# Expert 0's token gather reworked to produce the turned layout directly, with the router-phase order and the residual matmuls rearranged around it

A Trainium2 kernel in raw Bass, reviewed for correctness before it was run.

## The reference

~~~python
import jax, jax.numpy as jnp
from jax import lax
import numpy as np
D_MODEL = 1024
BATCH = 1
SEQ = 256
DEPTH = 1
HEAD_DIM = 64
ROT_DIM = HEAD_DIM // 4
ROPE_THETA = 500000.0
N_HEADS_A = 8
MOBA_BLOCK = 256
MOBA_TOPK = 3
MOBA_CHUNK = 64
DIL_PAIRS = ((128, 1), (512, 4), (2048, 16))
HEADS_PER_GROUP_B = 4
N_HEADS_B = HEADS_PER_GROUP_B * len(DIL_PAIRS)
WIDTH_A = N_HEADS_A * HEAD_DIM
WIDTH_B = N_HEADS_B * HEAD_DIM
WIDTH_B_OUT = HEADS_PER_GROUP_B * HEAD_DIM
IN_COLS = 3 * WIDTH_A + 3 * WIDTH_B + 2 * D_MODEL
N_EXPERTS = 32
TOP_K = 4
D_FF = D_MODEL
SWIGLU_LIMIT = 7.0
SWIGLU_ALPHA = 1.702
EXPERT_BLOCK = 128
NORM_EPS = 1e-5
kernel_name = "moba_dilated_gated_moe_hybrid"
def rmsnorm(x, g):
    xf = x.astype(jnp.float32)
    y = xf * lax.rsqrt(jnp.mean(xf * xf, axis=-1, keepdims=True) + NORM_EPS)
    return (y * g.astype(jnp.float32)).astype(x.dtype)
def partial_rope(x, pos):
    half = ROT_DIM // 2
    inv = jnp.float32(ROPE_THETA) ** (-jnp.arange(half, dtype=jnp.float32) / half)
    ang = pos.astype(jnp.float32)[:, None] * inv[None, :]
    cos = jnp.cos(ang)[None, :, None, :]
    sin = jnp.sin(ang)[None, :, None, :]
    xr = x[..., :ROT_DIM].astype(jnp.float32)
    x1, x2 = xr[..., :half], xr[..., half:]
    rot = jnp.concatenate([x1 * cos - x2 * sin, x2 * cos + x1 * sin], axis=-1).astype(x.dtype)
    return jnp.concatenate([rot, x[..., ROT_DIM:]], axis=-1)
def attend(s, mask, v, eq):
    s = jnp.where(mask, s, -jnp.inf)
    m = jnp.max(s, axis=-1, keepdims=True)
    m = jnp.where(jnp.isfinite(m), m, 0.0)
    p = jnp.exp(s - m)
    l = jnp.sum(p, axis=-1, keepdims=True)
    o = jnp.einsum(eq, p, v.astype(jnp.float32)) / jnp.maximum(l, 1.0)
    lse = jnp.where(l[..., 0] > 0, m[..., 0] + jnp.log(jnp.maximum(l[..., 0], 1.0)), -jnp.inf)
    return o, lse
def moba_attention(q, k, v):
    B_, S_, H, Dh = q.shape
    nb = -(-S_ // MOBA_BLOCK)
    S_p = nb * MOBA_BLOCK
    pad = ((0, 0), (0, S_p - S_), (0, 0), (0, 0))
    q, k, v = [jnp.pad(t, pad).transpose(0, 2, 1, 3) for t in (q, k, v)]
    scale = HEAD_DIM ** -0.5
    qb = q.reshape(B_, H, nb, MOBA_BLOCK, Dh)
    kb = k.reshape(B_, H, nb, MOBA_BLOCK, Dh)
    vb = v.reshape(B_, H, nb, MOBA_BLOCK, Dh)
    s_own = jnp.einsum('bhnqd,bhnkd->bhnqk', qb, kb).astype(jnp.float32) * scale
    causal = jnp.tril(jnp.ones((MOBA_BLOCK, MOBA_BLOCK), dtype=bool))
    o_own, lse_own = attend(s_own, causal, vb, 'bhnqk,bhnkd->bhnqd')
    o_own = o_own.reshape(B_, H, S_p, Dh)
    lse_own = lse_own.reshape(B_, H, S_p)
    k_mean = jnp.mean(kb.astype(jnp.float32), axis=3)
    gate = jnp.einsum('bhsd,bhnd->bhsn', q.astype(jnp.float32), k_mean)
    q_blk = jnp.arange(S_p) // MOBA_BLOCK
    past = jnp.arange(nb)[None, :] < q_blk[:, None]
    gate = jnp.where(past, gate, -jnp.inf)
    k_sel = min(MOBA_TOPK, nb)
    g_val, g_idx = lax.top_k(gate, k_sel)
    g_ok = jnp.isfinite(g_val)
    nc = S_p // MOBA_CHUNK
    def to_chunks(t):
        return jnp.moveaxis(t.reshape(B_, H, nc, MOBA_CHUNK, *t.shape[3:]), 2, 0)
    gather_blocks = jax.vmap(jax.vmap(lambda blocks, idx: blocks[idx]))
    def past_chunk(args):
        qc, ic, okc = args
        kg = gather_blocks(kb, ic).reshape(B_, H, MOBA_CHUNK, k_sel * MOBA_BLOCK, Dh)
        vg = gather_blocks(vb, ic).reshape(B_, H, MOBA_CHUNK, k_sel * MOBA_BLOCK, Dh)
        s = jnp.einsum('bhqd,bhqnd->bhqn', qc, kg).astype(jnp.float32) * scale
        mask = jnp.repeat(okc, MOBA_BLOCK, axis=-1)
        return attend(s, mask, vg, 'bhqn,bhqnd->bhqd')
    o_past, lse_past = lax.map(past_chunk, (to_chunks(q), to_chunks(g_idx), to_chunks(g_ok)))
    o_past = jnp.moveaxis(o_past, 0, 2).reshape(B_, H, S_p, Dh)
    lse_past = jnp.moveaxis(lse_past, 0, 2).reshape(B_, H, S_p)
    lse = jnp.logaddexp(lse_own, lse_past)
    o = o_own * jnp.exp(lse_own - lse)[..., None] + o_past * jnp.exp(lse_past - lse)[..., None]
    return o.transpose(0, 2, 1, 3)[:, :S_].reshape(B_, S_, H * Dh).astype(v.dtype)
def dilated_group(q, k, v, window, dilation):
    B_, S_, Hg, Dh = q.shape
    band = window // dilation
    span = dilation * band
    S_p = -(-S_ // span) * span
    L = S_p // dilation
    nb = L // band
    scale = HEAD_DIM ** -0.5
    def to_sub(t):
        t = jnp.pad(t, ((0, 0), (0, S_p - S_), (0, 0), (0, 0)))
        t = t.reshape(B_, L, dilation, Hg, Dh).transpose(0, 2, 3, 1, 4)
        return t.reshape(B_, dilation, Hg, nb, band, Dh)
    def with_prev(t):
        prev = jnp.pad(t, ((0, 0), (0, 0), (0, 0), (1, 0), (0, 0), (0, 0)))[:, :, :, :-1]
        return jnp.concatenate([prev, t], axis=4)
    qs, ks, vs = to_sub(q), to_sub(k), to_sub(v)
    kw, vw = with_prev(ks), with_prev(vs)
    s = jnp.einsum('brhnqd,brhnkd->brhnqk', qs, kw).astype(jnp.float32) * scale
    qi = jnp.arange(band)[:, None]
    kj = jnp.arange(2 * band)[None, :]
    dist = qi + band - kj
    in_band = (dist >= 0) & (dist <= band)
    no_prev = (jnp.arange(nb) == 0)[:, None, None] & (kj < band)[None]
    mask = in_band[None] & ~no_prev
    o, lse = attend(s, mask, vw, 'brhnqk,brhnkd->brhnqd')
    o = o.reshape(B_, dilation, Hg, L, Dh).transpose(0, 3, 1, 2, 4).reshape(B_, S_p, Hg, Dh)[:, :S_]
    lse = lse.reshape(B_, dilation, Hg, L).transpose(0, 3, 1, 2).reshape(B_, S_p, Hg)[:, :S_]
    return o, lse
def dilated_attention(q, k, v):
    B_, S_ = q.shape[:2]
    outs, lses = [], []
    for g, (win, dil) in enumerate(DIL_PAIRS):
        sl = slice(g * HEADS_PER_GROUP_B, (g + 1) * HEADS_PER_GROUP_B)
        o, l = dilated_group(q[:, :, sl], k[:, :, sl], v[:, :, sl], win, dil)
        outs.append(o)
        lses.append(l)
    o = jnp.stack(outs)
    wts = jax.nn.softmax(jnp.stack(lses), axis=0)
    out = jnp.sum(wts[..., None] * o, axis=0)
    return out.reshape(B_, S_, WIDTH_B_OUT).astype(v.dtype)
def moe_ffn(h, w_router, b_router, w_gate, b_gate, w_up, b_up, w_down, b_down):
    B_, S_, D = h.shape
    T = B_ * S_
    xt = h.reshape(T, D)
    logits = (xt @ w_router).astype(jnp.float32) + b_router.astype(jnp.float32)
    top_val, top_idx = lax.top_k(logits, TOP_K)
    probs = jax.nn.softmax(top_val, axis=-1)
    n_assign = T * TOP_K
    flat_e = top_idx.reshape(-1)
    flat_tok = jnp.repeat(jnp.arange(T, dtype=jnp.int32), TOP_K)
    flat_p = probs.reshape(-1)
    order = jnp.argsort(flat_e)
    e_sorted = flat_e[order]
    counts = jnp.bincount(flat_e, length=N_EXPERTS)
    padded = (counts + EXPERT_BLOCK - 1) // EXPERT_BLOCK * EXPERT_BLOCK
    start = jnp.cumsum(counts) - counts
    pend = jnp.cumsum(padded)
    pstart = pend - padded
    dest = pstart[e_sorted] + (jnp.arange(n_assign) - start[e_sorted])
    n_rows = -(-n_assign // EXPERT_BLOCK) * EXPERT_BLOCK + N_EXPERTS * EXPERT_BLOCK
    row_tok = jnp.zeros((n_rows,), jnp.int32).at[dest].set(flat_tok[order])
    row_p = jnp.zeros((n_rows,), jnp.float32).at[dest].set(flat_p[order])
    n_blk = n_rows // EXPERT_BLOCK
    blk_expert = jnp.minimum(jnp.searchsorted(pend, jnp.arange(n_blk) * EXPERT_BLOCK, side='right'),
                             N_EXPERTS - 1)
    x_rows = xt[row_tok].reshape(n_blk, EXPERT_BLOCK, D)
    def expert_block(args):
        xb, e = args
        g = xb @ w_gate[e] + b_gate[e]
        u = xb @ w_up[e] + b_up[e]
        g = jnp.minimum(g, SWIGLU_LIMIT)
        u = jnp.clip(u, -SWIGLU_LIMIT, SWIGLU_LIMIT)
        a = g * jax.nn.sigmoid(SWIGLU_ALPHA * g) * (u + 1.0)
        return a @ w_down[e] + b_down[e]
    y_rows = lax.map(expert_block, (x_rows, blk_expert)).reshape(n_rows, D)
    y = jax.ops.segment_sum(y_rows * row_p[:, None].astype(y_rows.dtype), row_tok, num_segments=T)
    return y.reshape(B_, S_, D).astype(h.dtype)
def setup_inputs(seed: int = 0) -> dict:
    key = jax.random.key(seed)
    ks = jax.random.split(key, 20)
    f32 = jnp.float32
    nrm = lambda k, shape, s: jax.random.normal(k, shape, f32) * s
    L, D, E, F = DEPTH, D_MODEL, N_EXPERTS, D_FF
    return {
        "x": nrm(ks[0], (BATCH, SEQ, D), 1.0),
        "ln_mix_g": 1.0 + nrm(ks[1], (L, D), 0.02),
        "w_in": nrm(ks[2], (L, D, IN_COLS), D ** -0.5),
        "b_gate_a": nrm(ks[3], (L, D), 0.02),
        "b_gate_b": nrm(ks[4], (L, D), 0.02),
        "w_o_a": nrm(ks[5], (L, WIDTH_A, D), WIDTH_A ** -0.5),
        "w_o_b": nrm(ks[6], (L, WIDTH_B_OUT, D), WIDTH_B_OUT ** -0.5),
        "w_out": nrm(ks[7], (L, D, D), D ** -0.5),
        "ln_ffn_g": 1.0 + nrm(ks[8], (L, D), 0.02),
        "w_router": nrm(ks[9], (L, D, E), D ** -0.5),
        "b_router": nrm(ks[10], (L, E), 0.01),
        "w_gate": nrm(ks[11], (L, E, D, F), D ** -0.5),
        "b_gate": nrm(ks[12], (L, E, F), 0.01),
        "w_up": nrm(ks[13], (L, E, D, F), D ** -0.5),
        "b_up": nrm(ks[14], (L, E, F), 0.01),
        "w_down": nrm(ks[15], (L, E, F, D), F ** -0.5),
        "b_down": nrm(ks[16], (L, E, D), 0.01),
        "ln_final_g": 1.0 + nrm(ks[17], (D,), 0.02),
    }
def reference(x, ln_mix_g, w_in, b_gate_a, b_gate_b, w_o_a, w_o_b, w_out, ln_ffn_g,
              w_router, b_router, w_gate, b_gate, w_up, b_up, w_down, b_down, ln_final_g):
    B_, S_, _ = x.shape
    pos = jnp.arange(S_)
    splits = [WIDTH_A, 2 * WIDTH_A, 3 * WIDTH_A,
              3 * WIDTH_A + WIDTH_B, 3 * WIDTH_A + 2 * WIDTH_B, 3 * WIDTH_A + 3 * WIDTH_B,
              3 * WIDTH_A + 3 * WIDTH_B + D_MODEL]
    for l in range(DEPTH):
        h = rmsnorm(x, ln_mix_g[l])
        proj = h @ w_in[l]
        qa, ka, va, qb, kb, vb, ga, gb = jnp.split(proj, splits, axis=-1)
        heads = lambda t, n: t.reshape(B_, S_, n, HEAD_DIM)
        qa = partial_rope(heads(qa, N_HEADS_A), pos)
        ka = partial_rope(heads(ka, N_HEADS_A), pos)
        qb = partial_rope(heads(qb, N_HEADS_B), pos)
        kb = partial_rope(heads(kb, N_HEADS_B), pos)
        o_a = moba_attention(qa, ka, heads(va, N_HEADS_A))
        o_b = dilated_attention(qb, kb, heads(vb, N_HEADS_B))
        mix = (jax.nn.sigmoid(ga + b_gate_a[l]) * (o_a @ w_o_a[l])
               + jax.nn.sigmoid(gb + b_gate_b[l]) * (o_b @ w_o_b[l]))
        x = x + mix @ w_out[l]
        h = rmsnorm(x, ln_ffn_g[l])
        x = x + moe_ffn(h, w_router[l], b_router[l], w_gate[l], b_gate[l], w_up[l], b_up[l],
                        w_down[l], b_down[l])
    return rmsnorm(x, ln_final_g)
_drawn_inputs = setup_inputs
def setup_inputs(seed=0):
    import zlib
    import numpy as np
    out = dict(_drawn_inputs(seed))
    spreads = {}
    factors = {'b_gate_a': 8.0,
     'b_gate_b': 21.472,
     'b_gate': 23.994,
     'b_up': 34.946,
     'b_down': 22.798,
     'ln_final_g': 23.799,
     'ln_mix_g': 2.675,
     'b_router': 3.093}
    for name, (base, spread) in spreads.items():
        noise = np.random.default_rng([zlib.crc32(name.encode()), seed]).standard_normal(out[name].shape)
        drawn = base * np.exp(spread * noise) if base else spread * noise
        out[name] = __import__('jax').numpy.asarray(drawn.astype(out[name].dtype))
    for name, factor in factors.items():
        out[name] = (out[name] * factor).astype(out[name].dtype)
    return out
~~~

## The kernel before

This version passed the check below.

Parts that the change does not touch are left out, as marked.

~~~python
from contextlib import ExitStack
import concourse.bass as bass
from concourse import mybir
P = 128
D = 1024
KT = D // P
SEQ = 256
NB = SEQ // P
HD = 64
HEADS_A = 8
HEADS_G = 4
DILATIONS = (1, 4, 16)
BAND = 128
NG = len(DILATIONS)
WIDTH_A = HEADS_A * HD
WIDTH_B = NG * HEADS_G * HD
QKV = 3 * WIDTH_A + 3 * WIDTH_B
ROT = 16
SCALE = HD ** -0.5
EPS = 1e-5
E = 32
TOP_K = 4
SLOTS = 64
MAX_OVER = SEQ * TOP_K // (SLOTS + 1)
PIECES = 6
RING = 10
RUN = 4
PARTS = 4
LAST = E - 2
ORDER = [(e, m, j) for e in range(LAST) for m in range(3) for j in range(2)]
ORDER += [(e, m, j) for e in (LAST, LAST + 1) for m in range(2) for j in range(2)]
ORDER += [(e, 2, j) for e in (LAST, LAST + 1) for j in range(2)]
FIRST = {(e, m): n for n, (e, m, j) in enumerate(ORDER) if j == 0}
FIVE = 5
TURNS = LAST // FIVE
PER_TURN = FIVE * PIECES // RING
LIMIT = 7.0
ALPHA = 1.702
FAR = 4096.0
HIDE = -1.0e30
# ... lines 41 to 44 left out
ALU = mybir.AluOpType
ACT = mybir.ActivationFunctionType
AX = mybir.AxisListType
CHUNK = 512
QK_CHUNKS = {0: 0, 1: 4, 3: 8, 4: 12, 5: 16}
V_CHUNKS = {2: (0, 512), 6: (512, 512), 7: (1024, 256)}
GATE_CHUNK0 = 8
N_CHUNKS = 12
CHUNK_COL = [0, 512, 1024, 1536, 2048, 2560, 3072, 3584, 3840, 4352, 4864, 5376]
QA, KA, QB, KB = 0, 4, 8, 14
C_ID, C_TRI, C_ONE, C_IOTA, C_EID, C_COS, C_SIN, C_PAIR, C_FAR, C_IOTF = 0, 128, 256, 384, 448, 449, 481, 513, 577, 705
N_CONST = 769
MASK_A = [(0, 128), (128, 256)]
MASK_B = [(384, 384), (768, 768)]
N_MASK = 1536
# ... lines 60 to 90 left out
def layer(nc, x, ln_mix_g, w_in, b_gate_a, b_gate_b, w_o_a, w_o_b, w_out, ln_ffn_g, w_router, b_router,
          w_gate, b_gate, w_up, b_up, w_down, b_down, ln_final_g, consts, masks, out):
    ctx = ExitStack()
    def sb(name, shape, dt=F32):
        return ctx.enter_context(nc.sbuf_tensor(name, shape, dt))
    def sem(name):
        return ctx.enter_context(nc.semaphore(name))
    with ctx:
# ... lines 99 to 160 left out
        y_out, g_fin = ring[0][:, 0:NB, :], ring[8][:, 0, :]
        def every_fourth(ap, r):
            return ap[:, :].rearrange("p (c r) -> p r c", r=RUN)[:, r, :]
        x_rows, g_act, sig = work[:, 1792:2304], v_tok[:, 1, 768:1280], attn[:, 24 * SEQ:26 * SEQ]
# ... lines 165 to 190 left out
        ps = ctx.enter_context(nc.psum_tensor("ps", [P, 8, 512], F32))
        G, U, X, DN, Y = 0, 1, 2, 3, 4
        PROJ = ((0, 1), (4, 5))
        MIX = (0, 1, 6, 7)
        PV = 7
        SCORES = ((3, 2), (5, 4), (3, 2), (5, 4), (3, 2), (3, 5), (3, 2), (3, 5))
        LATE = (5, 6, 7)
        COPIED_BEFORE = (0, 0, 2, 4, 6, 9, 11, 13)
# ... lines 199 to 231 left out
        pv_done, o_ready = sem("pv_done"), sem("o_ready")
        gate_done, gate_read = sem("gate_done"), sem("gate_read")
        gates_ready = sem("gates_ready")
        mix_step, mix_ready = sem("mix_step"), sem("mix_ready")
        res_ready = sem("res_ready")
        ld_bias, bias_hi_ready, bias_lo_ready = sem("ld_bias"), sem("bias_hi_ready"), sem("bias_lo_ready")
        logit_done, rt_step = sem("logit_done"), sem("rt_step")
        w_rt_ready, ht_dve, ht_act = sem("w_rt_ready"), sem("ht_dve"), sem("ht_act")
        rt_exp_in, rt_exp = sem("rt_exp_in"), sem("rt_exp")
        chosen_ready, prob_ready = sem("chosen_ready"), sem("prob_ready")
        pos0_done, pos_done, prob_turned, prob_t_ready = sem("pos0_done"), sem("pos_done"), sem("prob_turned"), sem("prob_t_ready")
        count_done, nov_ready, ostart_done, tab_ready, tab_done, over_ready = (
            sem("count_done"), sem("nov_ready"), sem("ostart_done"), sem("tab_ready"), sem("tab_done"), sem("over_ready"))
        pieces_used = sem("pieces_used")
        pick_ready = sem("pick_ready")
        first_sel = sem("first_sel")
        sel_ready, gathered, x_rows_ready = sem("sel_ready"), sem("gathered"), sem("x_rows_ready")
        xg_turned, xg_half, xg_ready = sem("xg_turned"), sem("xg_half"), sem("xg_ready")
        g_ready, sig_done, act_ready = sem("g_ready"), sem("sig_done"), sem("act_ready")
        sel_step, g_step, u_step, selp_step = sem("sel_step"), sem("g_step"), sem("u_step"), sem("selp_step")
        a_turned, a_t_ready, y_ready = sem("a_turned"), sem("a_t_ready"), sem("y_ready")
        selp_ready, sel_turned, sel_t_ready = sem("selp_ready"), sem("sel_turned"), sem("sel_t_ready")
        combined = sem("combined")
        y_gained, fin_act = sem("y_gained"), sem("fin_act")
        fin_step, fin_ready, stored = sem("fin_step"), sem("fin_ready"), sem("stored")
        x_v = x[0].rearrange("(b p) d -> b p d", p=P)
        out_v = out[0].rearrange("(b p) d -> b p d", p=P)
        win_v = w_in[0].rearrange("(k p) n -> p k n", p=P)
        row_v = [t[0].rearrange("(k p) -> k p", p=P) for t in (ln_mix_g, b_gate_a, b_gate_b)]
        expert_v = [t[0].rearrange("e (j p r) f -> e j p r f", p=P, r=RUN) for t in (w_gate, w_up, w_down)]
        row_order = (0, 1, 4, 2, 5, 3, 6, 7)
        split_at = {k: n for n, k in enumerate(row_order)}
        units = [("a", h, None) for h in range(HEADS_A)]
        units += [("b", 2 * q + j, b) for q in range(HEADS_G // 2) for b in range(NB) for j in range(2)]
        N_UNITS = len(units)
        def unit_rows(u):
            kind, h, b = units[u]
            if kind == "a":
                return [(0, 0, 128, MASK_A[0][0]), (1, 128, 256, MASK_A[1][0])]
            return [(b, 0, MASK_B[b][1], MASK_B[b][0])]
        def unit_blocks(u):
            kind, h, b = units[u]
            if kind == "a":
                return [(0, 0, 0, HD * h, True, True), (1, 128, 0, HD * h, True, False),
                        (1, 256, 1, HD * h, False, True)]
            last = NG * (b + 1) - 1
            return [(b, P * (g * (b + 1) + kb), kb, WIDTH_A + HD * (HEADS_G * g + h),
                     g == 0 and kb == 0, g * (b + 1) + kb == last) for g in range(NG) for kb in range(b + 1)]
        def unit_out(u):
            kind, h, b = units[u]
            return (h // 2 if kind == "a" else 4 + h // 2), h % 2
        def width(u):
            return len(unit_blocks(u)) * P
        def parts_after(u):
            return [(GATE_CHUNK0 + 1 + u // 4, q) for q in ((0,), (1,), (2, 3), ())[u % 4]]
        n_soft = [sum(len(unit_rows(v)) for v in range(u)) for u in range(N_UNITS + 1)]
        tile_end = [0, 1, 2, 3, 5, 7]
        block = ctx.enter_context(nc.Block())
        @block.sync
        def _(sp):
            sp.dma_start(xs[:, 0, :], x_v[0]).then_inc(ld_x[0], 16)
            def chunk(c):
                if c >= 4:
# ... lines 295 to 298 left out
            def piece(n, e):
                m, j = n % PIECES // 2, n % 2
                sp.dma_start(ring[n % RING][:], expert_v[m][e, j]).then_inc(ld_ring[n % RING], 16)
            sp.dma_start(xs[:, 1, :], x_v[1]).then_inc(ld_x[1], 16)
            sp.dma_start(cst[:, 0:P], consts[:, 0:P]).then_inc(ld_cst, 16)
            for q in range(PARTS):
# ... lines 305 to 402 left out
        def _(act):
# ... lines 404 to 421 left out
            act.wait_ge(ld_x[1], 16)
            act.activation(work[:, 1024:2048], xs[:, 1, :], ACT.Square, accum_out=stat[:, 1:2]).then_inc(sq_act, 1)
            for q in range(PARTS):
                act.wait_ge(ld_first[q], 16)
# ... lines 426 to 463 left out
            for u in range(N_UNITS):
# ... lines 465 to 478 left out
                evac_gate(u)
                while tiles_out < len(tile_end) and 2 * tile_end[tiles_out] + 2 <= u - 1:
                    evac_o(tiles_out)
                    tiles_out += 1
# ... lines 483 to 514 left out
            def square_residual(b, h):
                n = 2 * b + h
                act.wait_ge(res_ready, n + 1)
                if n:
                    act.wait_ge(sq_res, n)
                act.activation(work[:, 1792:2304], xs[:, b, 512 * h:512 * h + 512], ACT.Square, scale=D ** -0.5,
                               accum_out=stat[:, 44 + n:45 + n]).then_inc(sq_res, 1)
            def turned_residual(b, h):
                act.wait_ge(x_turned, 4 + 2 * b + h + 1)
                act.activation(h_t[:, 4 * h:4 * h + 4, P * b:P * b + P],
                               ps[:, 6 + h, :].rearrange("p (k t) -> p k t", t=P), ACT.Copy).then_inc(ht_act, 1)
            square_residual(0, 0)
            square_residual(0, 1)
            turned_residual(0, 1)
            square_residual(1, 0)
            square_residual(1, 1)
            turned_residual(1, 0)
            turned_residual(1, 1)
            for b in range(NB):
                act.wait_ge(rt_exp_in, b + 1)
                act.activation(top_e[:, 4 * b:4 * b + 4], top_v[:, 8 * b:8 * b + 4], ACT.Exp,
                               bias=stat[:, 30 + b:31 + b], accum_out=stat[:, 32 + b:33 + b]).then_inc(rt_exp, 1)
            def item_sigmoid(n):
                act.wait_ge(g_ready, n + 1)
                act.activation(sig, g_act, ACT.Sigmoid, scale=ALPHA).then_inc(sig_done, 1)
            def turned_selection(count, bank=DN, dst=sel_ts[0]):
                act.wait_ge(sel_turned, count)
                act.activation(dst, ps[:, bank, 0:SEQ], ACT.Copy).then_inc(sel_t_ready, 1)
            def gathered_out(n):
                act.wait_ge(gathered, n + 1)
                act.activation(x_rows, ps[:, X, :], ACT.Copy).then_inc(x_rows_ready, 1)
            def turned_activation(n, dst=a_t):
                act.wait_ge(a_turned, n + 1)
                act.activation(dst.rearrange("p (h j) c -> p j h c", h=2),
                               ps[:, G, :].rearrange("p (j h c) -> p j h c", h=2, c=SLOTS), ACT.Copy)\
                   .then_inc(a_t_ready, 1)
            def item_out(n, used):
                act.wait_ge(pieces_used, used)
                act.activation(y_bufs[0], ps[:, DN, :], ACT.Copy).then_inc(y_ready, 1)
            def expert(n):
                if n == 0:
                    act.wait_ge(prob_turned, 1)
                    act.activation(prob_t, ps[0:E, DN, 0:SEQ], ACT.Copy).then_inc(prob_t_ready, 1)
                item_sigmoid(n)
                if n:
                    gathered_out(n + 1)
                    turned_selection(n)
                turned_activation(n)
                if n == 0:
                    gathered_out(n + 1)
                item_out(n, n * PIECES + 6)
            def last_pair():
                item_sigmoid(LAST)
                gathered_out(LAST + 1)
                turned_selection(LAST)
                turned_activation(LAST)
                item_sigmoid(LAST + 1)
                turned_selection(LAST + 1, bank=X)
                turned_activation(LAST + 1, x_g)
                item_out(LAST, FIRST[LAST, 2] + 2)
                turned_selection(E, bank=X, dst=sel_ts[1])
                act.wait_ge(pieces_used, FIRST[LAST + 1, 2] + 2)
                act.activation(y_bufs[1][0:SLOTS], ps[0:SLOTS, U, :], ACT.Copy).then_inc(y_ready, 1)
            gathered_out(0)
            for n in range(LAST):
                expert(n)
            last_pair()
            act.wait_ge(over_ready, 1)
            count = act.value_load(over_i[0:1, 16:17], min_val=0, max_val=MAX_OVER)
            with act.If(count > 0):
                with act.Fori(0, count) as k:
                    n = k + E
                    gathered_out(n)
                    item_sigmoid(n)
                    turned_activation(n)
                    item_out(n, n * PIECES + 6)
                    turned_selection(n + 1)
            for b in range(NB):
                act.wait_ge(combined, (count + E) * 4 - (2 * NB - 2 - 2 * b))
# ... lines 594 to 596 left out
            act.wait_ge(y_gained, 1)
            act.activation(y_out[:, 0, 0:512], xs[:, 0, 0:512], ACT.Copy, scale=stat[:, 16:17]).then_inc(fin_act, 1)
            act.wait_ge(rstd_ready, 3 * NB)
            act.wait_ge(y_gained, 2)
            act.activation(y_out[:, 1, 512:1024], xs[:, 1, 512:1024], ACT.Copy, scale=stat[:, 17:18]).then_inc(fin_act, 1)
            act.wait_ge(fin_act, 2)
            act.dma_start(out_v[1][:, 512:1024], y_out[:, 1, 512:1024]).then_inc(stored, 16)
        @block.tensor
        def _(pe):
            def turn(out_ap, in_ap):
                n = in_ap.shape[0]
                return pe.transpose(out_ap, in_ap, ident[0:n, 0:n])
            pe.wait_ge(ld_cst, 16)
            pe.wait_ge(ld_mix, 16)
# ... lines 611 to 628 left out
            def lo_by_hi(c, b, bank, n, last=False):
                pe.wait_ge(h_lo_ready, 2 * (b + 1))
                for k in range(KT):
                    mm = pe.matmul(ps[:, bank, 0:n], h_lo[:, b, k, :], w_hi[:, c % 2, k, 0:n],
                                   start=False, stop=(last and k == KT - 1))
                return mm
            def hi_by_lo(c, b, bank, n, last=False):
                for k in range(KT):
                    if k % 2 == 0:
                        pe.wait_ge(lo_ready, PARTS * c + k // 2 + 1)
                    mm = pe.matmul(ps[:, bank, 0:n], h_hi[:, b, k, :], w_lo[:, c % 4, k, 0:n],
                                   start=False, stop=(last and k == KT - 1))
                return mm
            turn_input(0)
            turn_input(1)
# ... lines 644 to 797 left out
            def out_product(b, h, ks):
                bank = 2 + 2 * b + h
                cut, half = slice(P * b, P * b + P), slice(512 * h, 512 * h + 512)
                for k in ks:
                    if b == 0 and h == 0:
                        pe.wait_ge(mix_lo_ready, k + 1)
                        pe.wait_ge(wx_lo_ready, split_at[k] + 1)
# ... lines 805 to 807 left out
                    if k == KT - 1:
                        mm.then_inc(wout_done, 1)
                    elif k != row_order[6] and (b, h) == (1, 1):
                        mm.then_inc(row_used, 1)
            def turn_residual(b, h):
                pe.wait_ge(res_ready, 2 * b + h + 1)
                for k in range(4):
                    mm = turn(ps[:, 6 + h, P * k:P * k + P], every_fourth(xs[:, b, 512 * h:512 * h + 512], k))
                mm.then_inc(x_turned, 1)
            def logits_of(b, h):
# ... lines 818 to 824 left out
                if h:
                    mm.then_inc(logit_done, 1)
            def residual_in(b, h, start=False):
                pe.matmul(ps[:, Y + 2 * b + h, :], ident, xs[:, b, 512 * h:512 * h + 512], start=start, stop=False,
                          skip_group_check=True)
            def keep_busy(count):
                for _ in range(count):
                    pe.matmul(ps[:, Y + 3, :], bias_tab[:, 0, 0:P], bias_tab[:, 1, :], start=True, stop=True)
            for k in row_order[0:6]:
                for b in range(NB):
                    for h in range(2):
                        out_product(b, h, (k,))
            out_product(0, 0, row_order[6:])
            out_product(0, 1, row_order[6:])
            turn_residual(0, 0)
            out_product(1, 0, row_order[6:])
            turn_residual(0, 1)
            out_product(1, 1, row_order[6:])
            pe.wait_ge(w_rt_ready, 1)
            pe.wait_ge(bias_hi_ready, 2)
            pe.wait_ge(bias_lo_ready, 1)
            logits_of(0, 0)
            logits_of(0, 1)
            turn_residual(1, 0)
            turn_residual(1, 1)
            residual_in(0, 0, start=True)
            logits_of(1, 0)
            pe.wait_ge(chosen_ready, 1)
            pe.matmul(ps[:, DN, 0:E], tri_far, chosen[:, 0, :], start=True, stop=True).then_inc(pos0_done, 1)
            logits_of(1, 1)
            def gather_block(b):
                for h in range(2):
                    mm = pe.matmul(ps[SLOTS * h:SLOTS * h + SLOTS, X, :], sel[:, b, :],
                                   xs[:, b, 512 * h:512 * h + 512], start=(b == 0), stop=(b == NB - 1),
                                   skip_group_check=True)
                if b == NB - 1:
                    mm.then_inc(gathered, 1)
            def gather(n):
                pe.wait_ge(sel_ready, n)
                for b in range(NB):
                    gather_block(b)
            def down_biases(b):
                pe.wait_ge(ld_bdn, 16 * 4)
                for q in range(4):
                    at = SEQ * (q % 2)
                    pe.matmul(ps[:, Y + 2 * b + q // 2, at:at + SEQ], prob_t[:, P * b:P * b + P], b_dn[q],
                              start=False, stop=False, skip_group_check=True)
            pe.matmul(ps[:, G, E:2 * E], ones, chosen[:, 0, :], start=True, stop=False)
            pe.wait_ge(first_sel, 1)
            gather_block(0)
            residual_in(0, 1, start=True)
            pe.wait_ge(chosen_ready, 2)
            pe.matmul(ps[:, G, E:2 * E], tri_far, chosen[:, 1, :], start=False, stop=True).then_inc(pos_done, 1)
            keep_busy(2)
            def turn_rows(bank, rows_ap):
                for j in range(4):
                    mm = turn(ps[:, bank, P * j:P * j + P], every_fourth(rows_ap, j))
                return mm
            def turn_gathered(n):
                pe.wait_ge(x_rows_ready, n + 1)
                turn_rows(X, x_rows).then_inc(xg_turned, 1)
            def turn_activation(n):
                pe.wait_ge(act_ready, n + 1)
                turn_rows(G, a_rows).then_inc(a_turned, 1)
            def product(m, n, bank, lhs, at, landed, bias=True, between=None, first=False, opening=False):
                if bias:
                    if m == 0:
                        pe.wait_ge(pick_ready, n + 1)
                    pe.matmul(ps[:, bank, :], pick_bias[:], bias_tab[:, m, :], start=True, stop=False, skip_group_check=True)
                    if m == 0 and first:
                        pe.wait_ge(xg_half, 1)
                    elif m == 0:
                        pe.wait_ge(xg_ready, n + 1)
                for j in range(2):
                    final = at + j == E * PIECES - 1
                    starts = first_rows(at + j) if opening and at + j in ld_part else []
                    if not starts and not final and at + j not in halved:
                        pe.wait_ge(ld_ring[(at + j) % RING], landed((at + j) // RING))
                    if first and (m, j) == (0, 1):
                        pe.wait_ge(xg_ready, 1)
                    for r in range(RUN):
                        k = RUN * j + r
                        if starts and r == starts[-1]:
                            pe.wait_ge(ld_ring[(at + j) % RING], landed((at + j) // RING))
                        elif r in starts:
                            pe.wait_ge(ld_part[at + j][starts.index(r)], 16)
                        if final and r != 1:
                            pe.wait_ge(ld_last[max(r - 1, 0)], 16)
                        if at + j in halved and r % 2 == 0:
                            pe.wait_ge(halved[at + j][r // 2], 16)
                        for h in range(2):
                            mm = pe.matmul(ps[SLOTS * h:SLOTS * h + SLOTS, bank, :], lhs[:, k, :],
                                           ring[(at + j) % RING][:, r, 512 * h:512 * h + 512],
                                           start=(k == 0 and not bias), stop=(k == KT - 1), skip_group_check=True)
                        if opening and at + j < PIECES and r + 1 in first_rows(at + j + RING):
                            mm.then_inc(parts_used, 1)
                    mm.then_inc(pieces_used, 1)
                    if j == 0 and between is not None:
                        between()
            def turn_selection(count, bank=DN):
                if bank == DN:
                    pe.wait_ge(y_ready, count)
                pe.wait_ge(selp_ready, count)
                for b in range(NB):
                    mm = turn(ps[:, bank, P * b:P * b + P], sel_p[:, b, :])
                mm.then_inc(sel_turned, 1)
            def combine(count, bs=range(NB), first=False, last=0):
                pe.wait_ge(sel_t_ready, count)
                for b in bs:
                    for h in range(2):
                        rows_of = slice(SLOTS * h, SLOTS * h + SLOTS)
                        mm = pe.matmul(ps[:, Y + 2 * b + h, :], sel_ts[last][rows_of, P * b:P * b + P], y_bufs[last][rows_of, :],
                                       start=(first and b == 1), stop=False, skip_group_check=True)
                        mm.then_inc(combined, 1)
            pe.wait_ge(first_sel, 2)
            gather_block(1)
            for b in range(NB):
                mm = pe.matmul(ps[0:E, U, 0:1], chosen[:, b, :], ones[:, 0:1], start=(b == 0), stop=(b == NB - 1))
            mm.then_inc(count_done, 1)
            keep_busy(2)
            turn_gathered(0)
            keep_busy(1)
            def second_turned():
                turn_gathered(1)
            def five(t, first=False):
                def landed(rounds):
                    return (t * PER_TURN + (rounds + 1)) * 16
                for i in range(FIVE):
                    n = t * FIVE + i
                    opening = first and i == 0
                    product(0, n, G, x_g, i * PIECES, landed, first=opening, opening=first)
                    if opening:
                        pe.wait_ge(prob_ready, 2)
                        for b in range(NB):
                            mm = turn(ps[0:E, DN, P * b:P * b + P], prob[:, b, :])
                        mm.then_inc(prob_turned, 1)
                        pe.wait_ge(nov_ready, 1)
                        pe.matmul(ps[0:E, Y + 3, 0:1], tri[0:E, 0:E], tab[:, 32:33], start=True, stop=True).then_inc(ostart_done, 1)
                    if not opening:
                        gather(n + 1)
                        turn_selection(n)
                    product(1, n, U, x_g, i * PIECES + 2, landed, opening=first)
                    if opening:
                        pe.wait_ge(tab_ready, 1)
                        pe.matmul(ps[:, Y + 2, 0:33], ones[0:E, :], tab[:, 0:33], start=True, stop=True).then_inc(tab_done, 1)
                    if opening:
                        gather(n + 1)
                    else:
                        turn_gathered(n + 1)
                    if first and i == 1:
                        pe.wait_ge(over_ready, 1)
                    if not opening:
                        combine(n, first=(first and i == 1))
                    turn_activation(n)
                    if opening:
                        pe.wait_ge(prob_t_ready, 1)
                    pe.wait_ge(a_t_ready, n + 1)
                    product(2, n, DN, a_t, i * PIECES + 4, landed, bias=False, opening=first,
                            between=second_turned if opening else None)
                    if first and i == 3:
                        down_biases(0)
                        down_biases(1)
                    if first and i == 4:
                        residual_in(1, 0)
                        residual_in(1, 1)
            def landed_once(rounds):
                return 16 * (rounds + 1)
            def last_pair():
                def at(e, m):
                    return FIRST[e, m]
                product(0, LAST, G, x_g, at(LAST, 0), landed_once)
                gather(LAST + 1)
                turn_selection(LAST)
                product(1, LAST, U, x_g, at(LAST, 1), landed_once)
                turn_gathered(LAST + 1)
                combine(LAST)
                turn_activation(LAST)
                pe.wait_ge(a_t_ready, LAST + 1)
                product(0, LAST + 1, G, x_g, at(LAST + 1, 0), landed_once)
                turn_selection(LAST + 1, bank=X)
                product(1, LAST + 1, U, x_g, at(LAST + 1, 1), landed_once)
# ... lines 1006 to 1015 left out
                combine(LAST + 1, bs=(0,))
            five(0, first=True)
            with pe.Fori(1, TURNS) as t:
                five(t)
# ... lines 1020 to 1023 left out
            with pe.If(count > 0):
                with pe.Fori(0, count) as k:
                    n = k + E
                    def landed_over(rounds):
                        return (k + (rounds + 1)) * 16
                    gather(n)
                    turn_gathered(n)
                    product(0, n, G, x_g, E * PIECES, landed_over)
                    product(1, n, U, x_g, E * PIECES + 2, landed_over)
# ... lines 1033 to 1039 left out
        def _(dve):
# ... lines 1041 to 1043 left out
            def normalise(n, b):
                dve.wait_ge(rstd_ready, n + 1)
                dve.tensor_scalar(xn[:, b, :], xs[:, b, :], stat[:, 12 + n:13 + n], None, ALU.mult)\
                   .then_inc(xn_ready, 1)
            dve.wait_ge(ld_x[0], 16)
            dve.tensor_tensor_reduce(work[:, 0:1024], xs[:, 0, :], xs[:, 0, :], 1.0, 0.0, ALU.mult, ALU.add,
                                     stat[:, 0:1]).then_inc(sq_done, 1)
            dve.wait_ge(sq_done, 1)
# ... lines 1052 to 1233 left out
            def residual(b, h):
                q = slice(512 * h, 512 * h + 512)
                dve.wait_ge(wout_done, 2 * b + h + 1)
                dve.tensor_tensor(xs[:, b, q], xs[:, b, q], ps[:, 2 + 2 * b + h, :], ALU.add).then_inc(res_ready, 1)
                dve.wait_ge(res_ready, 2 * b + h + 1)
            def residual_norm(b):
# ... lines 1240 to 1261 left out
            def select_first(b, pos_ap):
                dve.tensor_scalar(sel[:, b, :], iota_far, pos_ap[:, 0:1], stat[:, 14 + b:15 + b], ALU.is_equal, ALU.mult)\
                   .then_inc(first_sel, 1)
            residual(0, 0)
            residual(0, 1)
# ... lines 1267 to 1280 left out
            def pick_biases(e):
                dve.tensor_copy(pick_bias[:].rearrange("p (h c) -> p h c", c=SLOTS),
                                pairs_id[:, :, bass.ds(e, 1)].broadcast_to([P, 2, SLOTS])).then_inc(pick_ready, 1)
            pick_biases(0)
            gain = cols[:, 24:32].rearrange("p (h j a) -> p j h a", h=2, a=1).broadcast_to([P, 4, 2, SLOTS])
            rstd_b = stat[:, 14:16].rearrange("p (b a) -> p b a", a=1).broadcast_to([P, NB, SLOTS])
            iota_b = iota.rearrange("p (a c) -> p a c", a=1).broadcast_to([P, NB, SLOTS])
            def at_expert(tab_ap, e):
                return tab_ap[:, :, bass.ds(e, 1)].broadcast_to([P, NB, SLOTS])
            def select(n, e, slot_ids=iota_b):
                dve.tensor_tensor(sel, slot_ids, at_expert(pos, e), ALU.is_equal).then_inc(sel_step, 1)
                dve.wait_ge(sel_step, n)
                dve.tensor_tensor(sel, sel, rstd_b, ALU.mult).then_inc(sel_ready, 1)
            def select_p(n, e, slot_ids=iota):
                out = sel_p.rearrange("p b (h c) -> p b h c", c=SLOTS)
                ids = slot_ids.rearrange("p (b h c) -> p b h c", b=1, h=1).broadcast_to([P, NB, 2, SLOTS])
                for tab_ap, op in ((pos, ALU.is_equal), (prob, ALU.mult)):
                    of = tab_ap[:, :, bass.ds(e, 1)].rearrange("p b (h c) -> p b h c", c=1).broadcast_to([P, NB, 2, SLOTS])
                    ins = dve.tensor_tensor(out, ids if op == ALU.is_equal else out, of, op)
                    if op == ALU.is_equal:
                        ins.then_inc(selp_step, 1)
                        dve.wait_ge(selp_step, n + 1)
                    else:
                        ins.then_inc(selp_ready, 1)
            def gathered_out(n):
                dve.wait_ge(xg_turned, n + 1)
                dve.tensor_tensor(x_g.rearrange("p (h j) c -> p j h c", h=2),
                                  ps[:, X, :].rearrange("p (j h c) -> p j h c", h=2, c=SLOTS),
                                  gain, ALU.mult).then_inc(xg_ready, 1)
            def gate_part(n, used):
                dve.wait_ge(pieces_used, used)
                dve.tensor_scalar(g_act, ps[:, G, :], LIMIT, None, ALU.min).then_inc(g_ready, 1)
                dve.wait_ge(sig_done, n + 1)
                dve.tensor_tensor(g_act, g_act, sig, ALU.mult).then_inc(g_step, 1)
            def up_part(n, used):
                dve.wait_ge(pieces_used, used)
                dve.tensor_scalar(u_act, ps[:, U, :], LIMIT, -LIMIT, ALU.min, ALU.max).then_inc(u_step, 1)
                dve.wait_ge(u_step, n + 1)
                dve.wait_ge(g_step, n + 1)
                dve.scalar_tensor_tensor(a_rows, u_act, 1.0, g_act, ALU.add, ALU.mult).then_inc(act_ready, 1)
            dve.wait_ge(xg_turned, 1)
            for h in range(2):
                dve.tensor_tensor(x_g[:, 4 * h:4 * h + 4, :],
                                  ps[:, X, :].rearrange("p (j h c) -> p j h c", h=2, c=SLOTS)[:, :, h, :],
                                  gain[:, :, h, :], ALU.mult).then_inc(xg_ready if h else xg_half, 1)
            weigh(0)
            weigh(1)
            dve.wait_ge(count_done, 1)
            cnt = ps[0:E, U, 0:1]
            step(dve.tensor_scalar(tab[:, 33:34], cnt, float(SLOTS), None, ALU.is_gt))
            step(dve.tensor_scalar(tab[:, 34:35], cnt, float(2 * SLOTS), None, ALU.is_gt))
            step(dve.tensor_scalar(tab[:, 35:36], cnt, float(3 * SLOTS), None, ALU.is_gt))
            dve.tensor_reduce(tab[:, 32:33], tab[:, 33:36], AX.X, ALU.add).then_inc(nov_ready, 1)
            dve.wait_ge(nov_ready, 1)
            def overflow_table():
                dve.wait_ge(ostart_done, 1)
                step(dve.tensor_scalar(tab[:, 36:52], iota[0:E, 0:16], ps[0:E, Y + 3, 0:1], None, ALU.subtract))
                step(dve.tensor_scalar(tab[:, 0:16], tab[:, 36:52], tab[:, 32:33], None, ALU.is_lt))
                step(dve.tensor_scalar(tab[:, 16:32], tab[:, 36:52], 0.0, None, ALU.is_ge))
                step(dve.tensor_tensor(tab[:, 16:32], tab[:, 0:16], tab[:, 16:32], ALU.mult))
                step(dve.tensor_scalar(tab[:, 36:52], tab[:, 36:52], 1.0, float(SLOTS), ALU.add, ALU.mult))
                step(dve.tensor_tensor(tab[:, 0:16], tab[:, 36:52], tab[:, 16:32], ALU.mult))
                dve.tensor_scalar(tab[:, 16:32], tab[:, 16:32], cst[0:E, C_EID:C_EID + 1], None, ALU.mult).then_inc(tab_ready, 1)
# ... lines 1344 to 1347 left out
            def expert(n):
# ... lines 1349 to 1358 left out
                if n == 0:
                    overflow_out()
                gathered_out(n + 1)
            def last_pair():
                select(LAST + 1, LAST + 1)
# ... lines 1364 to 1368 left out
                up_part(LAST, FIRST[LAST, 1] + 2)
                gathered_out(LAST + 1)
                gate_part(LAST + 1, FIRST[LAST + 1, 0] + 2)
                dve.wait_ge(sel_turned, LAST + 1)
                select_p(LAST + 1, LAST + 1)
                up_part(LAST + 1, FIRST[LAST + 1, 1] + 2)
                dve.wait_ge(pieces_used, FIRST[LAST + 1, 2] + 2)
                dve.tensor_copy(y_bufs[1][SLOTS:P], ps[SLOTS:P, U, :]).then_inc(y_ready, 1)
            for n in range(LAST):
                expert(n)
# ... lines 1379 to 1399 left out
            for b in range(NB):
                q = slice(512 * b, 512 * b + 512)
                final_norm(b)
                dve.tensor_tensor(xs[:, b, q], ps[:, Y + 3 * b, :], g_fin[:, q], ALU.mult).then_inc(y_gained, 1)
            for b in (1, 0):
                q = slice(512 - 512 * b, 1024 - 512 * b)
# ... lines 1406 to 1408 left out
_INS = ["x", "ln_mix_g", "w_in", "b_gate_a", "b_gate_b", "w_o_a", "w_o_b", "w_out", "ln_ffn_g", "w_router", "b_router",
        "w_gate", "b_gate", "w_up", "b_up", "w_down", "b_down", "ln_final_g"]
def kernel(**inputs):
# ... lines 1412 to 1419 left out
    for name, a in given.items():
        arrays[f"in_{name}_dram"] = a
        args.append(nc.dram_tensor(f"in_{name}_dram", a.shape, _mybir.dt.from_np(a.dtype), kind="ExternalInput").ap())
    out = nc.dram_tensor("out_dram", (1, SEQ, D), _mybir.dt.float32, kind="ExternalOutput").ap()
# ... lines 1424 to 1427 left out
~~~

## The change

For the first expert, the gather now uses the residual `xs` as the stationary operand and `sel` as the moving one. The gathered rows therefore land in PSUM already turned, and the ScalarE copy and four transposes drop off the critical path. VectorE applies the norm gain in two halves, each released as soon as its half of the gather is complete. One residual transpose moves ahead of the first logits, the filler matmuls go, and the residual adds into the output banks move to later slack.

~~~diff
--- before.py
+++ after.py
@@ -243,9 +243,9 @@
         count_done, nov_ready, ostart_done, tab_ready, tab_done, over_ready = (
             sem("count_done"), sem("nov_ready"), sem("ostart_done"), sem("tab_ready"), sem("tab_done"), sem("over_ready"))
         pieces_used = sem("pieces_used")
         pick_ready = sem("pick_ready")
-        first_sel = sem("first_sel")
+        first_sel, first_half = sem("first_sel"), sem("first_half")
         sel_ready, gathered, x_rows_ready = sem("sel_ready"), sem("gathered"), sem("x_rows_ready")
         xg_turned, xg_half, xg_ready = sem("xg_turned"), sem("xg_half"), sem("xg_ready")
         g_ready, sig_done, act_ready = sem("g_ready"), sem("sig_done"), sem("act_ready")
         sel_step, g_step, u_step, selp_step = sem("sel_step"), sem("g_step"), sem("u_step"), sem("selp_step")
@@ -526,10 +526,10 @@
             square_residual(0, 0)
             square_residual(0, 1)
             turned_residual(0, 1)
             square_residual(1, 0)
+            turned_residual(1, 0)
             square_residual(1, 1)
-            turned_residual(1, 0)
             turned_residual(1, 1)
             for b in range(NB):
                 act.wait_ge(rt_exp_in, b + 1)
                 act.activation(top_e[:, 4 * b:4 * b + 4], top_v[:, 8 * b:8 * b + 4], ACT.Exp,
@@ -540,9 +540,9 @@
             def turned_selection(count, bank=DN, dst=sel_ts[0]):
                 act.wait_ge(sel_turned, count)
                 act.activation(dst, ps[:, bank, 0:SEQ], ACT.Copy).then_inc(sel_t_ready, 1)
             def gathered_out(n):
-                act.wait_ge(gathered, n + 1)
+                act.wait_ge(gathered, n)
                 act.activation(x_rows, ps[:, X, :], ACT.Copy).then_inc(x_rows_ready, 1)
             def turned_activation(n, dst=a_t):
                 act.wait_ge(a_turned, n + 1)
                 act.activation(dst.rearrange("p (h j) c -> p j h c", h=2),
@@ -574,9 +574,8 @@
                 item_out(LAST, FIRST[LAST, 2] + 2)
                 turned_selection(E, bank=X, dst=sel_ts[1])
                 act.wait_ge(pieces_used, FIRST[LAST + 1, 2] + 2)
                 act.activation(y_bufs[1][0:SLOTS], ps[0:SLOTS, U, :], ACT.Copy).then_inc(y_ready, 1)
-            gathered_out(0)
             for n in range(LAST):
                 expert(n)
             last_pair()
             act.wait_ge(over_ready, 1)
@@ -842,13 +841,12 @@
             out_product(1, 1, row_order[6:])
             pe.wait_ge(w_rt_ready, 1)
             pe.wait_ge(bias_hi_ready, 2)
             pe.wait_ge(bias_lo_ready, 1)
+            turn_residual(1, 0)
             logits_of(0, 0)
             logits_of(0, 1)
-            turn_residual(1, 0)
             turn_residual(1, 1)
-            residual_in(0, 0, start=True)
             logits_of(1, 0)
             pe.wait_ge(chosen_ready, 1)
             pe.matmul(ps[:, DN, 0:E], tri_far, chosen[:, 0, :], start=True, stop=True).then_inc(pos0_done, 1)
             logits_of(1, 1)
@@ -868,21 +866,27 @@
                 for q in range(4):
                     at = SEQ * (q % 2)
                     pe.matmul(ps[:, Y + 2 * b + q // 2, at:at + SEQ], prob_t[:, P * b:P * b + P], b_dn[q],
                               start=False, stop=False, skip_group_check=True)
+            def first_gather(b, h):
+                for j in range(4):
+                    at = P * j + SLOTS * h
+                    mm = pe.matmul(ps[:, X, at:at + SLOTS], every_fourth(xs[:, b, 512 * h:512 * h + 512], j), sel[:, b, :],
+                                   start=(b == 0 and h == 0 and j == 0), stop=(b == NB - 1), skip_group_check=True)
+                return mm
             pe.matmul(ps[:, G, E:2 * E], ones, chosen[:, 0, :], start=True, stop=False)
             pe.wait_ge(first_sel, 1)
-            gather_block(0)
-            residual_in(0, 1, start=True)
+            first_gather(0, 0)
+            first_gather(0, 1)
             pe.wait_ge(chosen_ready, 2)
             pe.matmul(ps[:, G, E:2 * E], tri_far, chosen[:, 1, :], start=False, stop=True).then_inc(pos_done, 1)
-            keep_busy(2)
+            residual_in(0, 0, start=True)
             def turn_rows(bank, rows_ap):
                 for j in range(4):
                     mm = turn(ps[:, bank, P * j:P * j + P], every_fourth(rows_ap, j))
                 return mm
             def turn_gathered(n):
-                pe.wait_ge(x_rows_ready, n + 1)
+                pe.wait_ge(x_rows_ready, n)
                 turn_rows(X, x_rows).then_inc(xg_turned, 1)
             def turn_activation(n):
                 pe.wait_ge(act_ready, n + 1)
                 turn_rows(G, a_rows).then_inc(a_turned, 1)
@@ -933,18 +937,16 @@
                 for b in bs:
                     for h in range(2):
                         rows_of = slice(SLOTS * h, SLOTS * h + SLOTS)
                         mm = pe.matmul(ps[:, Y + 2 * b + h, :], sel_ts[last][rows_of, P * b:P * b + P], y_bufs[last][rows_of, :],
-                                       start=(first and b == 1), stop=False, skip_group_check=True)
+                                       start=(first and (b, h) != (0, 0)), stop=False, skip_group_check=True)
                         mm.then_inc(combined, 1)
             pe.wait_ge(first_sel, 2)
-            gather_block(1)
+            first_gather(1, 0).then_inc(first_half, 1)
+            first_gather(1, 1).then_inc(xg_turned, 1)
             for b in range(NB):
                 mm = pe.matmul(ps[0:E, U, 0:1], chosen[:, b, :], ones[:, 0:1], start=(b == 0), stop=(b == NB - 1))
             mm.then_inc(count_done, 1)
-            keep_busy(2)
-            turn_gathered(0)
-            keep_busy(1)
             def second_turned():
                 turn_gathered(1)
             def five(t, first=False):
                 def landed(rounds):
@@ -986,8 +988,10 @@
                         down_biases(1)
                     if first and i == 4:
                         residual_in(1, 0)
                         residual_in(1, 1)
+                    if first and i == 2:
+                        residual_in(0, 1)
             def landed_once(rounds):
                 return 16 * (rounds + 1)
             def last_pair():
                 def at(e, m):
@@ -1317,10 +1321,10 @@
                 dve.tensor_scalar(u_act, ps[:, U, :], LIMIT, -LIMIT, ALU.min, ALU.max).then_inc(u_step, 1)
                 dve.wait_ge(u_step, n + 1)
                 dve.wait_ge(g_step, n + 1)
                 dve.scalar_tensor_tensor(a_rows, u_act, 1.0, g_act, ALU.add, ALU.mult).then_inc(act_ready, 1)
-            dve.wait_ge(xg_turned, 1)
-            for h in range(2):
+            for h, turned in enumerate((first_half, xg_turned)):
+                dve.wait_ge(turned, 1)
                 dve.tensor_tensor(x_g[:, 4 * h:4 * h + 4, :],
                                   ps[:, X, :].rearrange("p (j h c) -> p j h c", h=2, c=SLOTS)[:, :, h, :],
                                   gain[:, :, h, :], ALU.mult).then_inc(xg_ready if h else xg_half, 1)
             weigh(0)
~~~

## The check

The check is the build for the chip, then a run in the instruction-level simulator with its race detector on. The run must end, and the outputs must be finite and agree with the reference within bounds. The ways it can end:

A. it passes
B. a data race: two accesses to the same memory (SBUF, PSUM or DRAM) that nothing orders, a PSUM bank conflict among them
C. a semaphore race: a wait that different increments can meet, or an increment or clear that is not ordered with a wait and can change what the wait sees
D. deadlock or hang: instructions wait on each other for ever, whether the build finds the cycle, the simulator stops, or the run times out
E. NaN or inf turns up in an output or on the way
F. wrong values: finite, but they differ from the reference by more than the check allows
G. a read of memory that was never written or still holds another tile's data, or an access out of bounds
H. the build refuses the kernel: no space, an operand or instruction that the hardware rules do not allow, or a check of the builder such as low-precision accumulation
I. the chip stops the program with an error

## The review, before the run

**Layout of the new gather.** `first_gather(b, h)` writes `ps[:, X, P*j + SLOTS*h : +64]` from `every_fourth(xs[...], j)`, so partition p holds column 512h + 4p + j. The old path (gather, copy, `turn_rows`) gave the same mapping. VectorE's `(j h c)` view reads it into `x_g[:, 4h + j, :]`. K = 128 tokens, M = 128 and N = 64 are legal. The arithmetic is still a one-hot times rstd.

**Accumulation bits in bank X.** Only (b, h, j) = (0, 0, 0) has `start=True`, which clears the bank's bits. The other seven b = 0 matmuls overwrite their clear columns, and the eight b = 1 matmuls add. No other matmul goes to bank 2 in between: positions go to G, `residual_in(0, 0)` to bank 4, and the count to U after the gather. Safe.

**Semaphore counts.**
- The first gather no longer bumps `gathered`, so `gather(n)` brings it to n, and the ScalarE wait is now n.
- `x_rows_ready` reaches n after `gathered_out(n)`, and `turn_gathered(n)` waits for n.
- `xg_turned` is 1 after `first_gather(1, 1)` and n+1 after `turn_gathered(n)`, which matches VectorE's `n + 1`.
- The turns, the last pair and the overflow loop shift consistently.
- `sel` is rewritten only after `xg_turned >= 1`, when every first-gather read is done.

**Output banks.** `combine(1, first=True)` now starts banks 5, 6 and 7. Bank 4 was started by `residual_in(0, 0, start=True)`. `residual_in(0, 1)` at i == 2, the down biases at i == 3 and `residual_in(1, *)` at i == 4 all add afterwards, once each. Safe.

**Moved residual transpose.** `turn_residual(1, 0)` overwrites bank 6 before `logits_of(0, 0)`. The earlier reader of bank 6 is the copy of `turn_residual(0, 0)`, which ScalarE does not do, so it must be on VectorE. What remains is `pe.wait_ge(res_ready, 3)`. That suffices if VectorE copies bank 6 before `residual(1, 0)`, which is the natural order, but those lines are not shown. ScalarE's matching swap keeps `x_turned` at 7 then 8 and adds no visible cycle.

**Least trusted place: the split handoff of bank X.** The tensor queue runs:

`first_gather(1, 0).then_inc(first_half, 1)`
`first_gather(1, 1).then_inc(xg_turned, 1)`

VectorE runs `for h, turned in enumerate((first_half, xg_turned))` with `dve.wait_ge(turned, 1)`, then reads `ps[:, X, :]` on all 128 partitions. With h = 0 it is released once the first four b = 1 matmuls finish. The next four write columns 64–127, 192–255, 320–383 and 448–511 of the same bank on the same partitions. VectorE reads 0–63, 128–191, 256–319 and 384–447.

The bytes are disjoint, but bank and quadrants are identical, and nothing orders the read against those four writes. `first_half` fires before them, and TensorE waits for `xg_half` only later, in `product(0, ...)`. The Trainium skill's "PSUM — Partial Sum Buffer" says a TensorE write and a VectorE read on one bank and quadrant collide even at disjoint columns, and that guarding must be by bank and quadrant rather than by address.

The old code waited for `xg_turned` before either half, so TensorE had finished with bank X. Elsewhere the kernel separates such pairs: the early positions sit in DN and the later ones in G, and the final copy of U is split at partition 64. Here the two halves share one bank and all partitions. The overlap is structural, because TensorE issues `first_gather(1, 1)` immediately after raising `first_half`.

Putting the h = 0 and h = 1 columns in different banks, or waiting for `xg_turned` before both reads, would remove it.

The remaining doubt is whether the detector works by bank or only by bytes.

Chances: A 15%, B 75%, C 2%, D 3%, E 1%, F 2%, G 1%, H 1%, I 0%.

Forecast: B

## The result

The version failed with a data race.

~~~text
PsumBankConflict: PSUM bank conflict (core 0): DVE READ(ps) and the earlier PE WRITE(ps) both use PSUM bank 2, partitions 0-31, and nothing orders them: the earlier instruction is PE instruction #1282 and engine DVE is only synchronized with PE instructions through #1278. Two engines may not access one 2048-byte PSUM bank within the same 32-partition quadrant at the same time, reads included and whether or not their bytes overlap (here partitions 0-127 on PE and 0-127 on DVE): the bank is one single-ported RAM per partition and the hardware does not arbitrate. On trn2 the NEFF runs to completion and NRT reports TRAINIUM_NC_ERROR_TYPE_PSUM_COLLISION (NRT_EXEC_COMPLETED_WITH_ERR, code 1004), a colliding read can return corrupted data and a colliding Activation or DVE write is mostly dropped; measured for every pairing of a PE write, an Activation read or write and a DVE read or write in one block, clean across quadrants and across banks. Order the two with a semaphore wait, or put them on different banks. (neuron-cc's scheduler fences such pairs, in a pass concourse does not run; Tile serializes the accesses to each PSUM bank.)
Prior Instruction I-2887 :  PE Matmult out=[dt.float32@ps_set+1472:[[4096, 128], [1, 64]]] in=[dt.float32@work_set+64:[[4608, 128], [1, 64]], dt.float32@xs_set+1539:[[2048, 128], [4, 128]]] start_tensor_calc=False stop_tensor_calc=True tile_size=(128, 128) tile_position=(0, 0)  update:S[xg_turned]++1
Current Instruction I-4726 : DVE TensorTensor wait:S[first_half]>=1 out=[dt.float32@o_t_set+768:[[1536, 128], [1, 256]]] in=[dt.float32@ps_set+1024:[[4096, 128], [128, 4], [1, 64]], dt.float32@cols_set+24:[[32, 128], [1, 4], [0, 64]]] op=AluOpType.mult  update:S[xg_half]++1
~~~

## The repair

A later version passed the same check. Against the failing version:

~~~diff
--- before.py
+++ after.py
@@ -184,18 +184,19 @@
         tab = work[0:E, 1280:1344]
         offs = work[:, 1344:1360]
         top_v = work[:, 1400:1416]
         top_f = work[:, 1416:1424]
         top_e = work[:, 1424:1432]
         top_i = sb("top_i", [P, NB, 8], U32)
         over_i = sb("over_i", [1, 20], I32)
         ps = ctx.enter_context(nc.psum_tensor("ps", [P, 8, 512], F32))
         G, U, X, DN, Y = 0, 1, 2, 3, 4
+        FIRST_X = (X, Y + 3)
         PROJ = ((0, 1), (4, 5))
         MIX = (0, 1, 6, 7)
         PV = 7
         SCORES = ((3, 2), (5, 4), (3, 2), (5, 4), (3, 2), (3, 5), (3, 2), (3, 5))
         LATE = (5, 6, 7)
         COPIED_BEFORE = (0, 0, 2, 4, 6, 9, 11, 13)
         ident = cst[:, C_ID:C_ID + P]
         tri = cst[:, C_TRI:C_TRI + P]
         ones = cst[:, C_ONE:C_ONE + P]
@@ -863,21 +864,21 @@
                     gather_block(b)
             def down_biases(b):
                 pe.wait_ge(ld_bdn, 16 * 4)
                 for q in range(4):
                     at = SEQ * (q % 2)
                     pe.matmul(ps[:, Y + 2 * b + q // 2, at:at + SEQ], prob_t[:, P * b:P * b + P], b_dn[q],
                               start=False, stop=False, skip_group_check=True)
             def first_gather(b, h):
                 for j in range(4):
-                    at = P * j + SLOTS * h
-                    mm = pe.matmul(ps[:, X, at:at + SLOTS], every_fourth(xs[:, b, 512 * h:512 * h + 512], j), sel[:, b, :],
-                                   start=(b == 0 and h == 0 and j == 0), stop=(b == NB - 1), skip_group_check=True)
+                    at = SLOTS * j
+                    mm = pe.matmul(ps[:, FIRST_X[h], at:at + SLOTS], every_fourth(xs[:, b, 512 * h:512 * h + 512], j), sel[:, b, :],
+                                   start=(b == 0 and j == 0), stop=(b == NB - 1), skip_group_check=True)
                 return mm
             pe.matmul(ps[:, G, E:2 * E], ones, chosen[:, 0, :], start=True, stop=False)
             pe.wait_ge(first_sel, 1)
             first_gather(0, 0)
             first_gather(0, 1)
             pe.wait_ge(chosen_ready, 2)
             pe.matmul(ps[:, G, E:2 * E], tri_far, chosen[:, 1, :], start=False, stop=True).then_inc(pos_done, 1)
             residual_in(0, 0, start=True)
             def turn_rows(bank, rows_ap):
@@ -1319,19 +1320,19 @@
             def up_part(n, used):
                 dve.wait_ge(pieces_used, used)
                 dve.tensor_scalar(u_act, ps[:, U, :], LIMIT, -LIMIT, ALU.min, ALU.max).then_inc(u_step, 1)
                 dve.wait_ge(u_step, n + 1)
                 dve.wait_ge(g_step, n + 1)
                 dve.scalar_tensor_tensor(a_rows, u_act, 1.0, g_act, ALU.add, ALU.mult).then_inc(act_ready, 1)
             for h, turned in enumerate((first_half, xg_turned)):
                 dve.wait_ge(turned, 1)
                 dve.tensor_tensor(x_g[:, 4 * h:4 * h + 4, :],
-                                  ps[:, X, :].rearrange("p (j h c) -> p j h c", h=2, c=SLOTS)[:, :, h, :],
+                                  ps[:, FIRST_X[h], 0:4 * SLOTS].rearrange("p (j c) -> p j c", c=SLOTS),
                                   gain[:, :, h, :], ALU.mult).then_inc(xg_ready if h else xg_half, 1)
             weigh(0)
             weigh(1)
             dve.wait_ge(count_done, 1)
             cnt = ps[0:E, U, 0:1]
             step(dve.tensor_scalar(tab[:, 33:34], cnt, float(SLOTS), None, ALU.is_gt))
             step(dve.tensor_scalar(tab[:, 34:35], cnt, float(2 * SLOTS), None, ALU.is_gt))
             step(dve.tensor_scalar(tab[:, 35:36], cnt, float(3 * SLOTS), None, ALU.is_gt))
             dve.tensor_reduce(tab[:, 32:33], tab[:, 33:36], AX.X, ALU.add).then_inc(nov_ready, 1)
~~~

## Which parts matter

Each of these was run through the same check:

- only the part of the repair at lines 193 to 193 (from `PROJ = ((0, 1), (4, 5))`) of the failing version: failed with a data race, as before
- the repair without its part at lines 872 to 874 (from `at = P * j + SLOTS * h`) of the failing version: failed with a data race, as before
- the repair without its part at lines 1328 to 1328 (from `ps[:, X, :].rearrange("p (j h c) -> p j h c", h=2, c=SLOTS)[:, :, h, :`) of the failing version: gave wrong values ("output 0 (1, 256, 1024): relative error 7.482e-02 (under 2e-2 is asked for); farthest at (0, 102, 641): 37.69545364379883 for 6.2132978439331055")

## Why

**The fault.** Expert 0's gather is split into two halves, released by two semaphores, but both halves live in PSUM bank 2 (`X`) on all 128 partitions. TensorE issues them back to back:

`first_gather(1, 0).then_inc(first_half, 1)`
`first_gather(1, 1).then_inc(xg_turned, 1)`

VectorE starts on the first half at once, through `for h, turned in enumerate((first_half, xg_turned)):` and `dve.wait_ge(turned, 1)`.

**How the message comes about.** The VectorE instruction waits on `S[first_half]>=1` and reads `ps_set+1024` as four runs of 64 with step 128. 1024 / 512 is bank 2, so this is the h = 0 read, which updates `xg_half`.

The TensorE instruction writes 64 columns at `ps_set+1472`, and 1472 = 1024 + 448. With `at = P * j + SLOTS * h`, 448 is j = 3, h = 1. Its `xs_set+1539` is 1024 + 512 + 3: b = 1, h = 1, j = 3. It is the last matmul of `first_gather(1, 1)`, which fits its `xg_turned` update.

The numbers fit too. VectorE is synchronised through PE instruction #1278, and the conflicting write is #1282. The four between, #1279 to #1282, are the four matmuls of `first_gather(1, 1)`. `first_half` covers none of them. TensorE waits for `xg_half` only later, in `product`, so nothing holds those writes back.

The bytes are disjoint: the read takes columns 0–63, 128–191, 256–319 and 384–447, and the writes take the other four runs. The rule goes by bank and 32-partition quadrant, so disjoint columns do not help. Before the change, VectorE waited for `xg_turned` before either half, and TensorE had then finished with the bank.

**The repair.** `FIRST_X = (X, Y + 3)` is banks 2 and 7. `first_gather` writes half h into `FIRST_X[h]`, columns 0–255. VectorE reads the same place. The early read in bank 2 can still overlap the second half's writes in time, but those now go to bank 7. This cures the conflict rather than quieting the check.

The start flag becomes `start=(b == 0 and j == 0)`, because each bank now needs its own clearing of the accumulation bits. No run isolates that flag.

**What the partial runs decide.**
- The definition of `FIRST_X` alone: same race. It is only a name for the other two parts.
- Without the TensorE part: same race. All writes still go to bank 2.
- Without the VectorE part: wrong values, relative error 7.482e-02, and no race reported. So moving the writes removes the conflict, and the read change keeps the layout consistent. In that run VectorE reads eight 64-column runs of bank 2, of which only columns 0–255 hold the new gather. The rest is presumably older data, perhaps from `out_product(0, 0)`, the last writer of that bank visible for those columns.

Nothing else in the change was touched by the repair: the `n` instead of `n + 1` waits, the moved `turn_residual(1, 0)`, the moved `residual_in` calls and the start flags in `combine`. The repaired version passed with all of them.

**Not settled.** Waiting for `xg_turned` before both reads would also order the accesses, at the price of the early release; not run. No run shows how much time either form saves.

## On a chip

Yes: the Trainium skill's PSUM page reports, measured on trn2, that a TensorE write and a VectorE read in one bank and quadrant at the same time raise a collision error (status 1004) even at disjoint columns, and that the reader mostly gets wrong data. Here the early read is released just as TensorE goes on to four more writes in the same bank, so an overlap is likely, and `x_g` for expert 0 could be corrupted. No chip run of this kernel is shown.

## The review in hindsight

The review was right. The deciding step was to take the two TensorE lines in queue order and ask what `first_half` covers: "`first_half` fires before them, and TensorE waits for `xg_half` only later". It then wrote out both sets of columns, saw that the bytes were disjoint, and still compared bank and quadrant instead of stopping there.

Its first remedy, separate banks for the two halves, is what the repair does. The parts it marked safe (semaphore counts, accumulation bits, output banks) are consistent with the repaired version, which keeps them, except for the gather's own start flag. The doubt it left open, whether the detector works by bank or only by bytes, is answered by the tool's words "whether or not their bytes overlap".

## What to carry to other kernels

When a change splits one PSUM result into halves so that a reader can start early, check which bank and which 32-partition quadrants the remaining writes use, not just which columns. A semaphore raised after the first half does not order the reader against the writes that follow it. If the halves go to different banks, check what else uses the second bank at that time, and move writer and reader together: here, moving only the reader kept the race and moving only the writer gave wrong values. Check also which matmul clears the accumulation bits of each bank (here the first one issued there, with `start=True`), and that no later one clears them on the 32-partition quadrants of a group in that bank while that group is open.
